# A change to a kernel

A Trainium2 kernel in Tile. Each change is traced through the code before it is run; then its result is given, and at the end why.

## The inputs

From the reference program:

~~~python
D_MODEL = 1024
BATCH = 1
SEQ = 2048
DEPTH = 1
CHUNK = 64
Q_BLOCK = 2 * CHUNK
HEAD_DIM = 64
MIX_WIDTH = D_MODEL
RWKV_WIDTH = MIX_WIDTH // 2
SB_WIDTH = MIX_WIDTH - RWKV_WIDTH
RWKV_HEADS = RWKV_WIDTH // HEAD_DIM
SB_HEADS = SB_WIDTH // HEAD_DIM
DECAY_LORA = 64
AAA_LORA = 64
GATE_LORA = 128
D_FF = 4 * D_MODEL
RMS_EPS = 1e-5
GN_EPS = 64e-5
RWKV_COLS = 3 * RWKV_WIDTH + DECAY_LORA + AAA_LORA + GATE_LORA
SB_COLS = 3 * SB_WIDTH
IN_COLS = RWKV_COLS + SB_COLS
kernel_name = "hybrid_rwkv7_stickbreak_block"
_first_inputs = setup_inputs
_narrow_inputs = setup_inputs
~~~

The reference program's inputs, by name, type and shape:

~~~text
x: float32 [1, 2048, 1024]
ln1_g: float32 [1, 1024]
w_in: float32 [1, 1024, 3328]
tok_mu: float32 [1, 1792]
w0: float32 [1, 512]
w_decay_up: float32 [1, 64, 512]
a0: float32 [1, 512]
w_aaa_up: float32 [1, 64, 512]
w_gate_up: float32 [1, 128, 512]
k_k: float32 [1, 512]
k_a: float32 [1, 512]
r_k: float32 [1, 8, 64]
gn_w: float32 [1, 512]
gn_b: float32 [1, 512]
sb_gain: float32 [1, 512]
w_out: float32 [1, 1024, 1024]
ln2_g: float32 [1, 1024]
w_up: float32 [1, 1024, 4096]
w_down: float32 [1, 4096, 1024]
lnf_g: float32 [1024]
~~~

## The kernel

This version passes the check below. Parts that the changes do not touch are left out, as marked.

~~~python
from contextlib import ExitStack
import numpy as np
import concourse.bass as bass
import concourse.tile as tile
from concourse import mybir
from concourse.masks import make_identity
F32 = mybir.dt.float32
F32R = mybir.dt.float32r
BF16 = mybir.dt.bfloat16
AF = mybir.ActivationFunctionType
ALU = mybir.AluOpType
PS = bass.MemoryType.PSUM
T, D, FF = 2048, 1024, 4096
def split_w(nc,pool,tag,src,shape,name,bufs=2,hi_eng='act',fbufs=None):
# ... lines 15 to 26 left out
def rstd_of(nc,pool,ssq,n,eps,consts,name,shape=[128,1],rt=""):
# ... lines 28 to 32 left out
def norm_T(nc,pool,psT,xt,gb,hT,tt,consts,name,tag='tr',bufs=1,inplace=False,jtag='junk',jbufs=1,xn=None):
# ... lines 34 to 36 left out
    nc.scalar.activation(junk,xt,AF.Square,accum_out=ssq)
    rs=rstd_of(nc,pool,ssq,D,1e-5,consts,name,rt='x')
    if inplace: xn=xt
    elif xn is None: xn=pool.tile([128,1024],F32,tag="xn",name="xn"+name,bufs=bufs)
# ... lines 41 to 48 left out
def stage3(tc,consts,x,ys,w_out,g2,w_up,w_down,gf,gnw,gnb,gaincol,out,x2d,VB=1):
    yd,vrd,bond,gd,sbd=ys
    nc=tc.nc; V=nc.vector; P=nc.gpsimd; A=nc.scalar; TE=nc.tensor
    with ExitStack() as ctx:
        rctx=ExitStack()
        rp=rctx.enter_context(tc.tile_pool(name="s3r",bufs=1,reuse_waits="tile",side="right"))
# ... lines 55 to 58 left out
        sp0=ctx.enter_context(tc.tile_pool(name="s3",bufs=1,reuse_waits="tile"))
        pp=ctx.enter_context(tc.tile_pool(name="p3",bufs=1,reuse_waits="tile",space=PS))
        hTs={}; accs={}
        def mixed(gt,sp,rp):
            n=f"{gt}"; rows=slice(128*gt,128*gt+128)
            yt=rp.tile([128,1024],F32,tag="yin",name="y3_"+n,bufs=2)
            vt=rp.tile([128,512],F32,tag="vin",name="v3_"+n,bufs=VB)
# ... lines 66 to 76 left out
            for k in (2,3,0,1):
                sq=rp.tile([128,4,64],F32,tag="gsq",name=f"gsq{n}{k}",bufs=1)
                A.activation(sq,y8[:,4*k:4*k+4],AF.Square)
                V.tensor_reduce(out=s[:,4*k:4*k+4],in_=sq,op=ALU.add,axis=mybir.AxisListType.X)
            P.tensor_scalar(s[:,0:8],s[:,0:8],1.0/64,64e-5,ALU.mult,ALU.add)
            P.tensor_scalar(s[:,8:16],s[:,8:16],1.0/64,1e-5,ALU.mult,ALU.add)
            P.tensor_tensor(out=s,in0=s,in1=consts['mhalf'][:,0:1].to_broadcast([128,16]),op=ALU.pow)
            V.tensor_tensor(out=y8,in0=y8,in1=per(s),op=ALU.mult)
            v8=vt.rearrange("p (h d) -> p h d",d=64)
            P.tensor_tensor(out=v8,in0=v8,in1=per(bo),op=ALU.mult)
            P.tensor_tensor(out=vt,in0=vt,in1=gnbb,op=ALU.add)
            P.tensor_tensor(out=yr,in0=yr,in1=gnwb,op=ALU.mult)
            V.tensor_tensor(out=yr,in0=yr,in1=vt,op=ALU.add)
# ... lines 90 to 96 stand in the diff
            yh=sp.tile([128,8,128],F32R,tag="yh",name=f"yh{gt}",bufs=2)
            yl=sp.tile([128,8,128],F32R,tag="yl",name=f"yl{gt}",bufs=2)
            for g in range(2):
                ps=pp.tile([128,4,128],F32,tag="tr",name=f"ytr{gt}{g}",bufs=2)
                for j in range(4):
                    TE.transpose(ps[:,j],yt[:,128*(4*g+j):128*(4*g+j+1)],consts['ident'])
                A.copy(yh[:,4*g:4*g+4],ps)
                V.tensor_tensor(out=yl[:,4*g:4*g+4],in0=ps,in1=yh[:,4*g:4*g+4].bitcast(F32),op=ALU.subtract)
            return yh,yl,xt
# ... lines 106 to 112 stand in the diff
                    V.tensor_tensor(out=dst[:,512*n:512*n+512],in0=ps,in1=xt[:,512*n:512*n+512],op=ALU.add)
                    if half and n: nc.sync.dma_start(out=x2d[128*tt:128*tt+128],in_=dst)
        g2b=sp0.tile([128,1024],F32,name="g2b"); nc.sync.dma_start(out=g2b,in_=g2.to_broadcast([128,1024]))
        def new_h(half,b):
            hTs[half,b]=[sp0.tile([128,8,512],F32R,tag=f"hT{b}{k}",name=f"hT{half}{b}{k}") for k in range(2)]
        def up(half,c,sp):
            gs=[]; ws=[]
            for f in range(2):
                ft=2*c+f
                gs.append([sp.tile([128,1024],F32R,tag=f"g{k}{f}",name=f"g{k}{half}{ft}",bufs=2) for k in "hl"])
                ws.append(split_w(nc,mw,"wu",w_up[ft],[128,8,128],f"wu{half}{ft}"))
            for f,b in ([(0,0),(1,0),(0,1),(1,1)] if c==0 else [(0,0),(0,1),(1,0),(1,1)]):
                wh,wl=ws[f]; gh,gl=gs[f]; n=f"{half}{2*c+f}{b}"; bl=slice(512*b,512*b+512)
                hT=hTs[half,b]
                ps=pp.tile([128,512],F32,tag="up",name="up"+n,bufs=3)
                for kt in range(8):
# ... lines 129 to 136 left out
        def down(half,c,gs,sp,after=None):
            ws=[split_w(nc,sp,"wd",w_down[128*(2*c+f):128*(2*c+f)+128],[128,1024],f"wd{half}{2*c+f}",hi_eng='dve') for f in range(2)]
            for tt in range(8):
                for n in range(2):
                    ps=pp.tile([128,512],F32,tag="dn",name=f"dn{half}{c}{tt}{n}",bufs=3)
                    for f in range(2):
                        gh,gl=gs[f]; wh,wl=ws[f]
                        mm3(nc,ps,gh[:,128*tt:128*tt+128],gl[:,128*tt:128*tt+128],wh[:,512*n:512*n+512],wl[:,512*n:512*n+512],f==0,f==1)
                    a=accs[half][tt][:,512*n:512*n+512]
                    V.tensor_tensor(out=a,in0=a,in1=ps,op=ALU.add)
                if after: after(tt)
        def final(half,tt,sp):
            a=accs[half][tt]
            o=sp.tile([128,1024],F32,tag="xn" if tt%2 or not half else "wdf",name=f"fo{half}{tt}",bufs=2)
            ssq=sp.tile([128,2],F32,tag="ssqf",name=f"fssq{half}{tt}",bufs=4)
            for n in range(2):
                sl=slice(512*n,512*n+512)
                A.activation(o[:,sl],a[:,sl],AF.Square,accum_out=ssq[:,n:n+1])
            rs=sp.tile([128,1],F32,tag="rsf",name=f"frs{half}{tt}",bufs=4)
# ... lines 156 to 162 stand in the diff
                    A.activation(o[:,sl],a[:,sl],AF.Copy,scale=rs)
                    P.tensor_tensor(out=o[:,sl],in0=o[:,sl],in1=gfb[:,sl],op=ALU.mult)
                else: V.scalar_tensor_tensor(out=o[:,sl],in0=a[:,sl],scalar=rs,in1=gfb[:,sl],op0=ALU.mult,op1=ALU.mult)
                nc.sync.dma_start(out=out[r0:r0+128,sl],in_=o[:,sl])
        accs[0]=[sp0.tile([128,1024],F32,tag=f"acc{i}",name=f"acc0_{i}") for i in range(8)]
        mw=ctx.enter_context(tc.tile_pool(name="s3u",bufs=1,reuse_waits="tile"))
        with tc.tile_pool(name="s3w",bufs=1,reuse_waits="tile") as wp:
            new_h(0,0)
            woh=[sp0.tile([128,8,512],F32R,tag=f"hT1{n}",name=f"wo{n}") for n in range(2)]
            wo=[[[woh[n][:,kt] for kt in range(8)] for n in range(2)],wol]
            for n,k in [(n,k) for n in range(2) for k in range(4)]:
# ... lines 174 to 200 left out
        gfb=ctx.enter_context(tc.tile_pool(name="s3g",bufs=1,reuse_waits="tile",side="right")).tile([128,1024],F32,name="gfb"); nc.sync.dma_start(out=gfb,in_=gf.to_broadcast([128,1024]))
        with tc.tile_pool(name="s3m",bufs=1,reuse_waits="tile") as mp:
            for c in range(16):
                gs=up(0,c,mp)
                if c==15:
                    for b in range(2):
                        new_h(1,b)
                        for tt in range(4):
                            xt=mp.tile([128,1024],F32,tag="xn",name=f"x2r{b}{tt}",bufs=2)
                            nc.sync.dma_start(out=xt,in_=x2d[128*(4*b+tt):128*(4*b+tt)+128])
                            norm_T(nc,mp,pp,xt,g2b,hTs[1,b],tt,consts,f"m1{b}{tt}",inplace=True)
                down(0,c,gs,mp,after=(lambda tt: final(0,tt,mp)) if c==15 else None)
            accs[1]=[sp0.tile([128,1024],F32,tag=f"acc{i}",name=f"acc1_{i}") for i in range(8)]
            for i in range(8): nc.sync.dma_start(out=accs[1][i],in_=x2d[128*i:128*i+128])
            for c in range(16):
                gs=up(1,c,mp)
                down(1,c,gs,mp,after=(lambda tt: final(1,tt,mp)) if c==15 else None)
def mk_consts(tc,cp):
    nc=tc.nc
    c={}
# ... lines 221 to 256 stand in the diff
                V_.tensor_tensor_scan(E[:,h,o:513][:,::-1],s[:,h,o:513][:,::-1],pad.to_broadcast([128,W+1]),init,ALU.mult,ALU.bypass)
# ... lines 258 to 265 stand in the diff
                if c0>=2*u+2: continue
                tr=pt.tile([128,2,256],F32,tag="tr",name=f"tr{n}{kt}{u}",bufs=2)
                for h in range(2):
                    for i in range(c0,2*u+2):
                        ga,o=gas[i]
                        TE.transpose(tr[:,h,128*(i-2*u):128*(i-2*u)+128],ga[:,h,o+128*kt:o+128*kt+128],consts['ident'])
                th=sp.tile([128,2,256],F32,tag="th",name=f"th{n}{kt}{u}",bufs=g['TH'])
                q=slice(128*(c0-2*u),256); qq=slice(128*c0,256*u+256)
                cnt[1]+=1
                if cnt[1]%8 in g['DV']: V_.tensor_copy(out=th[:,:,q],in_=tr[:,:,q])
                else: A.copy(th[:,:,q],tr[:,:,q])
                for h in range(2):
                    TE.matmul(OT[64*h:64*h+64,qq],lhsT=V[:,kt,64*h:64*h+64],rhs=th[:,h,q],start=j==b and kt==0 and u==0,stop=j==0 and kt==3 and u==1,skip_group_check=True)
        def finish(b,hp,OT):
            n=f"{b}{hp}"
            ots=sp.tile([128,512],F32,tag="ots",name="ots"+n,bufs=2)
            V_.tensor_copy(out=ots,in_=OT)
            o=pt.tile([128,4,128],F32,tag="tr",name="o"+n,bufs=2)
            for i in range(4): TE.transpose(o[:,i],ots[:,128*i:128*i+128],consts['ident'])
            osb=sp.tile([128,4,128],F32,tag="osb",name="osb"+n,bufs=2)
            A.copy(osb,o)
            nc.sync.dma_start(out=sbd[512*b:512*b+512,128*hp:128*hp+128].rearrange("(i p) d -> p i d",i=4),in_=osb)
        late=[None]
        def step(new):
# ... lines 290 to 310 stand in the diff
    m=cp.tile([128,128],F32R,name="cmask"); c['cmask']=m
    nc.gpsimd.memset(m.bitcast(F32),0.0)
    nc.gpsimd.affine_select(m,m.bitcast(F32),pattern=[[-1,128]],base=0,channel_multiplier=1,compare_op=ALU.is_gt,fill=-1e30)
C_DEC=float(np.exp(-0.5))
def rw_consts(tc,cp,c,smalls,wd,wa):
    nc=tc.nc
    sm=cp.tile([128,34],F32,name="smalls"); nc.sync.dma_start(out=sm,in_=smalls[:,0:34])
    c['mu']=sm[:,0:14]
    c['omu']=cp.tile([128,14],F32,name="omu"); nc.vector.tensor_scalar(c['omu'],sm[:,0:14],-1.0,1.0,ALU.mult,ALU.add)
    hv=cp.tile([128,16],F32,name="halves"); nc.vector.tensor_scalar_mul(hv,sm[:,14:30],0.5)
    c['w0h']=hv[:,0:4]; c['a0h']=hv[:,4:8]; c['kkh']=hv[:,8:12]; c['kah']=hv[:,12:16]; c['kk']=sm[:,22:26]
    c['kar']=cp.tile([128,4],F32,name="kar"); nc.vector.tensor_scalar(c['kar'],hv[:,12:16],-1.0,1.0,ALU.mult,ALU.add)
    c['sel']=cp.tile([128,2],F32,name="sel"); nc.vector.memset(c['sel'],0.0)
    nc.vector.memset(c['sel'][0:64,0:1],1.0); nc.vector.memset(c['sel'][64:128,1:2],1.0)
    c['selrk']=cp.tile([128,4,2],F32,name="selrk")
    for pr in range(4): nc.vector.tensor_scalar_mul(c['selrk'][:,pr],c['sel'],sm[:,30+pr:31+pr])
# ... lines 327 to 341 left out
    c['last']=cp.tile([128,14],F32,name="last"); nc.vector.memset(c['last'],0.0)
def inproj_h(nc,sp,pp,w_in,ct,hT,name,bufs=3,fb=2,WB=(2,2,2),c_hp=None):
    ps=pp.tile([128,512],F32,tag="mm",name=f"ip{name}",bufs=bufs)
    for hv in range(2):
# ... lines 346 to 352 left out
        for k in range(4):
            kt=4*hv+k
            mm3(nc,ps,wh[:,k],wl[:,k],hT[0][:,kt],hT[1][:,kt],kt==0,kt==7)
    return ps
def sb_proj(nc,sp,pp,w_in,kd,qd,vd,b,hT,c,pairs,inproj,tb=3):
    for pr in pairs:
        n=f"{b}{pr}"
        for ct,dst in ((18,kd),(14,qd)):
            ps=inproj(nc,sp,pp,w_in,ct+pr,hT,f"s{ct}"+n,bufs=tb)
            t=sp.tile([128,512],F32,tag="stg",name=f"qk{ct}"+n,bufs=c["SB"])
            with c['hp']():
                if ct==18: nc.scalar.copy(t,ps)
                else: nc.vector.tensor_copy(out=t,in_=ps)
            nc.sync.dma_start(out=dst[pr][:,512*b:512*b+512],in_=t)
        ps=inproj(nc,sp,pp,w_in,22+pr,hT,"sv"+n,bufs=tb)
        vt=sp.tile([128,512],F32,tag="stg",name="vt"+n,bufs=c["SB"])
        with c['hp'](): nc.scalar.copy(vt,ps)
        ps=pp.tile([128,4,128],F32,tag="mm",name="vT"+n,bufs=tb)
        for tt in range(4):
            nc.tensor.transpose(ps[:,tt],vt[:,128*tt:128*tt+128],c['ident'])
# ... lines 373 to 387 stand in the diff
        def t256(tag,name,bufs=TB): return sp.tile([128,256],F32,tag=tag,name=name,bufs=bufs)
        def shifted(ct,hT,n,tag,bufs,halves=False):
            ps=inproj_h(nc,sp,pp,w_in,ct,hT,n,WB=WB,c_hp=hp)
            with hp():
              pm=sp.tile([128,513],F32,tag="pm",name="pm"+n,bufs=2)
              P.tensor_copy(out=pm[:,0:1],in_=c['last'][:,ct:ct+1])
              A.activation(pm[:,1:513],ps,AF.Copy,scale=c['mu'][:,ct:ct+1])
              P.tensor_copy(out=c['last'][:,ct:ct+1],in_=pm[:,512:513])
              r=[]
              w=256 if halves else 512
              for i in range(512//w):
                o=sp.tile([128,w],F32,tag=tag,name=f"{tag}{n}{i}",bufs=bufs)
                V.scalar_tensor_tensor(out=o,in0=ps[:,w*i:w*i+w],scalar=c['omu'][:,ct:ct+1],in1=pm[:,w*i:w*i+w],op0=ALU.mult,op1=ALU.add)
# ... lines 401 to 407 stand in the diff
            rs,ks,vs=(t[:,tk] for t in rkv)
            uv=pp.tile([128,2,256],F32,tag="t",name="u"+n,bufs=3); u=uv[:,0]; vt=uv[:,1].rearrange("p (c d) -> p c d",d=128)
            as_=pp.tile([128,264],F32,tag="t",name="a"+n,bufs=3); a=as_[:,0:256]; st=as_[:,256:264].rearrange("p (c j) -> p c j",j=2)
            TE.matmul(u,lhsT=c['wda'][0:64,128*pr:128*pr+128],rhs=LW[0:64,tk],start=True,stop=True)
            TE.matmul(a,lhsT=c['wda'][64:128,128*pr:128*pr+128],rhs=LW[64:128,tk],start=True,stop=True)
            sg=t256("sg","sg"+n); A.activation(sg,u,AF.Tanh,scale=0.5,bias=c['w0h'][:,pr:pr+1])
            V.tensor_scalar(sg,sg,0.5,0.5,ALU.mult,ALU.add)
            ta=t256("ta","ta"+n); A.activation(ta,a,AF.Tanh,scale=0.5,bias=c['a0h'][:,pr:pr+1])
            V.tensor_tensor_scan(sg,c['smask'],sg,0.0,ALU.mult,ALU.add)
            Dt=sp.tile([128,4,65],F32,tag="Dt",name="Dt"+n,bufs=TB)
            V.memset(Dt[:,:,0:1],1.0)
            A.activation(Dt[:,:,1:65],sg.rearrange("p (c t) -> p c t",t=64),AF.Exp,scale=-C_DEC)
            V.tensor_copy(out=DC[:,:,pr],in_=Dt[:,:,64])
            Di=sg; A.activation(Di,sg,AF.Exp,scale=C_DEC)
            sq=t256("sq","sq"+n,1); A.activation(sq,ks,AF.Square,scale=c['kk'][:,pr:pr+1])
            for ch in range(4):
                ab=64 if ch%2==0 else 0
                TE.matmul(st[ab:ab+64,ch],lhsT=sq[:,64*ch:64*ch+64],rhs=c['sel'],start=True,stop=True)
            for e in range(2):
                ab=64 if e==0 else 0
                V.tensor_scalar_max(rnb[ab:ab+64,e::2],st[ab:ab+64,e::2],1e-24)
                V.reciprocal(rnb[ab:ab+64,e::2],rnb[ab:ab+64,e::2])
            km=t256("km","km"+n); V.tensor_scalar(km,ta,c['kah'][:,pr:pr+1],c['kar'][:,pr:pr+1],ALU.mult,ALU.add)
# ... lines 431 to 437 stand in the diff
            V.tensor_tensor(out=AR[:,:,0:4:3],in0=v4(rs),in1=D4[:,:,:,1:65],op=ALU.mult)
            rk=rs; P.tensor_tensor(out=rk,in0=rs,in1=km,op=ALU.mult)
            V.scalar_tensor_tensor(out=AR[:,:,1:3],in0=v4(kkh),scalar=-2.0,in1=D4[:,:,:,0:64],op0=ALU.mult,op1=ALU.mult)
            V.tensor_tensor(out=BK[:,:,0:4:3],in0=v4(km),in1=v4(Di),op=ALU.mult)
# ... lines 442 to 450 stand in the diff
            rk,AR,BK,rnb=first
            bt=pp.tile([128,2,2],F32,tag="t",name="bt"+n,bufs=3)
# ... lines 453 to 459 stand in the diff
                    TE.matmul(p1[j][:,ch],lhsT=BK[64*j:64*j+64,ch//2,2*(ch%2):2*(ch%2)+2],rhs=AR[64*j:64*j+64,ch//2,2*(ch%2):2*(ch%2)+2],start=True,stop=True)
# ... lines 461 to 466 stand in the diff
                    ab=64 if e==0 else 0
                    for q in range(2):
                        o=ab+32*q
                        (P.tensor_copy if ASE=='p' else A.copy)(out=AS[o:o+32,cc],in_=P1[cc][o:o+32,e,:,o:o+32])
            nc.sync.dma_start(out=scr['A'][b][hf][pr].rearrange("c p t -> p c t"),in_=AS.rearrange("p c j t -> p (c j) t"))
            bsv=BK.rearrange("p c (e h) t -> p (c e) (h t)",e=2); BS=BK.rearrange("p c (e h) t -> p (c e) h t",e=2)
            P.tensor_tensor(out=bsv,in0=bsv,in1=DC[:,:,pr:pr+1].to_broadcast([128,4,128]),op=ALU.mult)
# ... lines 474 to 551 stand in the diff
            hT=[sp.tile([128,8,512],F32R,tag=f"hT{k}",name=f"hT{b}{k}",bufs=1) for k in range(2)]
            for tt in range(4):
                gt=4*b+tt; tk=slice(128*tt,128*tt+128); xs=[]
                ssq=sp.tile([128,2],F32,tag="ssq",name=f"ssq{gt}",bufs=4)
                for g in range(2):
                    xt=t512("rr" if tt<2 else "kk",f"x1_{gt}{g}",4); xs.append(xt)
                    with tc.high_priority(offset=6000 if gt==0 else 4000) if b==0 else ExitStack():
                        nc.sync.dma_start(out=xt,in_=x[128*gt:128*gt+128,512*g:512*g+512])
                    with tc.high_priority(offset=HH):
                        junk=sp.tile([128,512],BF16,tag="junk",name=f"junk{gt}{g}",bufs=1)
                        A.activation(junk,xt,AF.Square,accum_out=ssq[:,g:g+1])
                with tc.high_priority(offset=HH):
                    rs=sp.tile([128,1],F32,tag="rsx",name=f"rs{gt}",bufs=4)
                    P.tensor_tensor(out=rs,in0=ssq[:,0:1],in1=ssq[:,1:2],op=ALU.add)
                    P.tensor_scalar(rs,rs,1.0/D,1e-5,ALU.mult,ALU.add)
# ... lines 567 to 575 left out
        def lora(b,hT):
            LW=shifted(12,hT,f"w{b}","LW",LB)
            A.activation(LW[0:64],LW[0:64],AF.Tanh)
            return LW
        def pair(b,hT,pr):
            return (shifted(pr,hT,f"r{b}{pr}","rr",4),shifted(4+pr,hT,f"k{b}{pr}","kk",4),shifted(8+pr,hT,f"v{b}{pr}","vv",4))
        def gate(b,hT):
            GT=shifted(13,hT,f"g{b}","stg",SB)
            A.activation(GT,GT,AF.Tanh,scale=0.5)
            P.tensor_scalar(GT,GT,0.5,0.5,ALU.mult,ALU.add)
            wgs=t512("stg",f"wg{b}",SB); nc.sync.dma_start(out=wgs,in_=wg)
            for tt in range(4):
                g=pp.tile([128,512],F32,tag="mm",name=f"g{b}{tt}",bufs=3)
                TE.matmul(g,lhsT=GT[:,128*tt:128*tt+128],rhs=wgs,start=True,stop=True)
                gs=t512("stg",f"gs{b}{tt}",SB)
                A.copy(gs,g)
                nc.sync.dma_start(out=gd[512*b+128*tt:512*b+128*tt+128],in_=gs)
# ... lines 593 to 624 stand in the diff
    nc = tc.nc
    with ExitStack() as ctx:
        cp = ctx.enter_context(tc.tile_pool(name="c", bufs=1))
        dp = ctx.enter_context(tc.tile_pool(name="dr", bufs=1, space=bass.MemoryType.DRAM))
        c = mk_consts(tc, cp)
        dram = lambda name, shape: dp.tile(shape, F32, name=name)
        kd, qd = dram("kd", [4, 128, T]), dram("qd", [4, 128, T])
        vd = [dram(f"vd{h}", [128, 16, 128]) for h in range(4)]
        scr = {k: [[dram(f"scr{k}{b}{h}", [4, 4, 128, 32]) for h in range(2)] for b in range(4)] for k in "AX"}
        yd, vrd, gd, sbd = (dram(n, [T, 512]) for n in ("yd", "vrd", "gd", "sbd"))
        bond = dram("bond", [T, 8])
        x2d = dram("x2d", [T // 2, D])
# ... lines 637 to 646 stand in the diff
def by_column_tile(w):
    k, n = w.shape
    return np.ascontiguousarray(w.reshape(k // 128, 128, n // 128, 128).transpose(2, 1, 0, 3))
def kernel(**inputs):
    import concourse.bacc as bacc
    from concourse.bass_utils import run_bass_kernel_spmd
    i = {k: np.asarray(v) for k, v in inputs.items()}
    arrays = {
        "x": i["x"][0],
        "smalls": np.concatenate([columns(i[k]) for k in ("tok_mu", "w0", "a0", "k_k", "k_a", "r_k", "sb_gain")], axis=1),
        "w_in": by_column_tile(i["w_in"][0]),
        "wd": i["w_decay_up"][0],
        "wa": i["w_aaa_up"][0],
        "wg": i["w_gate_up"][0],
# ... lines 661 to 677 left out
~~~

## The check

Each version is built for the chip and then run in the instruction-level simulator with its race detector on. The run must end, and the outputs must be finite and agree with the reference within bounds. A version can fail by a data race, a semaphore race, a deadlock, NaN or inf, wrong values, a read of memory that it has not written, or a refusal by the build. The simulator fills memory that was never written with NaN and refuses most reads of bytes that still belong to an earlier tile. Tile gives a tile its slot at its first write; tiles of one tag take their slots in the order in which the code first writes them, while other ready work may be reordered; a deadlock over slots is found when the kernel is built.

## Change 1, to the kernel above

~~~diff
--- before.py
+++ after.py
@@ -90,7 +90,7 @@
             V.tensor_tensor(out=yr,in0=yr,in1=gt_,op=ALU.mult)
             return yt
         def prep(half,tt,sp,rp):
-            gt=half*8+tt
+            gt=8-half*8+tt
             yt=mixed(gt,sp,rp)
             xt=rp.tile([128,1024],F32,tag="xin",name=f"x3_{gt}",bufs=2)
             nc.sync.dma_start(out=xt,in_=x[128*gt:128*gt+128])
@@ -106,7 +106,7 @@
         def outproj(half,tiles,wo):
             for n in range(2):
                 for tt,(yh,yl,xt) in tiles:
-                    gt=half*8+tt; dst=xt if half else accs[0][tt]
+                    gt=8-half*8+tt; dst=xt if half else accs[0][tt]
                     ps=pp.tile([128,512],F32,tag="dn",name=f"op{gt}{n}",bufs=3)
                     for kt in range(8):
                         mm3(nc,ps,yh[:,kt],yl[:,kt],wo[0][n][kt],wo[1][:,kt,512*n:512*n+512],kt==0,kt==7)
@@ -156,7 +156,7 @@
             P.tensor_tensor(out=rs,in0=ssq[:,0:1],in1=ssq[:,1:2],op=ALU.add)
             P.tensor_scalar(rs,rs,1.0/D,1e-5,ALU.mult,ALU.add)
             P.tensor_tensor(out=rs,in0=rs,in1=consts['mhalf'],op=ALU.pow)
-            r0=1024*half+128*tt
+            r0=1024*(1-half)+128*tt
             for n in range(2):
                 sl=slice(512*n,512*n+512)
                 if n and tt<7:
@@ -221,36 +221,40 @@
     c['ident']=cp.tile([128,128],F32,name="ident"); make_identity(nc,c['ident'])
     c['mhalf']=cp.tile([128,1],F32,name="mhalf"); nc.gpsimd.memset(c['mhalf'],-0.5)
     return c
-def stage2(tc,consts,kd,qd,vd,sbd,cfg=None):
+def stage2(tc,consts,kd,qd,vd,sbd,rw,scr,vrd,yd,cfg=None):
     nc=tc.nc; V_=nc.vector; A=nc.scalar; P=nc.gpsimd; TE=nc.tensor
-    g=dict(GA=9,E=6,TH=4,QB=3,DV=(1,4,7))
+    g=dict(GA=8,E=6,TH=4,QB=2,DV=(1,4,7),KV=4,CB=3)
     g.update(cfg or {})
     with ExitStack() as ctx:
         sp=ctx.enter_context(tc.tile_pool(name="s2",bufs=1,reuse_waits="tile"))
         pz=ctx.enter_context(tc.tile_pool(name="p2z",bufs=1,reuse_waits="tile",space=PS))
         pp=ctx.enter_context(tc.tile_pool(name="p2",bufs=1,reuse_waits="tile",space=PS))
         pt=ctx.enter_context(tc.tile_pool(name="p2t",bufs=1,reuse_waits="tile",space=PS,side="right"))
+        pc=ctx.enter_context(tc.tile_pool(name="p2c",bufs=1,reuse_waits="tile",space=PS,side="right"))
         keeps=[sp.tile([128,2,513],F32,name=f"keep{i}") for i in range(2)]
         for k in keeps: P.memset(k[:,:,512:513],1.0)
         pad=pp.tile([128,1],F32,name="pad"); V_.memset(pad,0.0)
-        kv={}; cnt=[0,0]
-        def load(hp,j):
-            K=sp.tile([128,512],F32,name=f"K{hp}{j}"); V=sp.tile([128,4,128],F32,name=f"V{hp}{j}")
+        cnt=[0,0]
+        def load(b,hp,j):
+            n=f"{b}{hp}{j}"
+            K=sp.tile([128,512],F32,tag="K",name="K"+n,bufs=g['KV']); V=sp.tile([128,4,128],F32,tag="V",name="V"+n,bufs=g['KV'])
             nc.sync.dma_start(out=K,in_=kd[hp][:,512*j:512*j+512])
             nc.sync.dma_start(out=V,in_=vd[hp][:,4*j:4*j+4])
-            kv[hp,j]=(K,V)
-        def front(b,hp,j,Q,carry,i):
-            n=f"{b}{hp}{j}"; K=kv[hp,j][0]
+            return K,V
+        def front(b,hp,j,Q,K,carry,i):
+            n=f"{b}{hp}{j}"
             W=128*(i+1) if j==b else 512; o=512-W
-            z=pz.tile([128,2,512],F32,tag="z",name=f"z{n}{i}",bufs=2)
-            for h in range(2):
-                TE.matmul(z[:,h,0:W],lhsT=Q[64*h:64*h+64,128*i:128*i+128],rhs=K[64*h:64*h+64,0:W],start=True,stop=j<b,skip_group_check=True)
-            if j==b:
-                for h in range(2): TE.matmul(z[:,h,W-128:W],lhsT=consts['identr'],rhs=consts['cmask'],start=False,stop=True,skip_group_check=True)
             s=keeps[cnt[0]%2]; cnt[0]+=1
-            A.activation(s[:,:,o:512],z[:,:,0:W],AF.Sigmoid,scale=-0.125)
             ga=sp.tile([128,2,512],F32,tag="ga",name=f"ga{n}{i}",bufs=g['GA'])
-            A.activation(ga[:,:,o:512],z[:,:,0:W],AF.Sigmoid,scale=0.125)
+            for c0 in range(0,W,256):
+                w=min(256,W-c0); last=j==b and c0+w==W
+                z=pz.tile([128,2,256],F32,tag="z",name=f"z{n}{i}{c0}",bufs=2)
+                for h in range(2):
+                    TE.matmul(z[:,h,0:w],lhsT=Q[64*h:64*h+64,128*i:128*i+128],rhs=K[64*h:64*h+64,c0:c0+w],start=h==0,stop=not last and h==1,skip_group_check=True)
+                if last:
+                    for h in range(2): TE.matmul(z[:,h,w-128:w],lhsT=consts['identr'],rhs=consts['cmask'],start=False,stop=h==1,skip_group_check=True)
+                A.activation(s[:,:,o+c0:o+c0+w],z[:,:,0:w],AF.Sigmoid,scale=-0.125)
+                A.activation(ga[:,:,o+c0:o+c0+w],z[:,:,0:w],AF.Sigmoid,scale=0.125)
             E=sp.tile([128,2,513],F32,tag="E",name=f"E{n}{i}",bufs=g['E'])
             for h in range(2):
                 init=1.0 if j==b else carry[i][h]
@@ -258,8 +262,8 @@
             P.tensor_tensor(out=ga[:,:,o:512],in0=ga[:,:,o:512],in1=E[:,:,o+1:513],op=ALU.mult)
             carry[i]=[E[:,h,o:o+1] for h in range(2)]
             return ga,o
-        def back(b,hp,j,gas,OT,kt):
-            n=f"{b}{hp}{j}"; V=kv[hp,j][1]
+        def back(b,hp,j,V,gas,OT,kt):
+            n=f"{b}{hp}{j}"
             i0=kt if j==b else 0; q0=128*i0
             for u in range(2):
                 c0=max(i0,2*u)
@@ -290,21 +294,91 @@
             prev,late[0]=late[0],new
             for i in range(4):
                 if new:
-                    b,hp,j,Q,carry,gas,st=new
-                    gas.append(front(b,hp,j,Q,carry,i))
+                    b,hp,j,Q,K,V,carry,gas,st=new
+                    gas.append(front(b,hp,j,Q,K,carry,i))
                 if prev:
-                    b,hp,j,Q,carry,gas,st=prev
+                    b,hp,j,Q,K,V,carry,gas,st=prev
                     if j==b and i==0: st.append(pp.tile([128,512],F32,tag="OT",name=f"OT{b}{hp}",bufs=1))
-                    back(b,hp,j,gas,st[0],i)
+                    back(b,hp,j,V,gas,st[0],i)
                     if j==0 and i==3: finish(b,hp,st[0])
-        for b in range(4):
-            for hp in range(4):
-                load(hp,b)
-                Q=sp.tile([128,512],F32,tag="Q",name=f"Q{b}{hp}",bufs=g['QB'])
-                nc.sync.dma_start(out=Q,in_=qd[hp][:,512*b:512*b+512])
-                carry=[None]*4; st=[]
-                for j in range(b,-1,-1): step((b,hp,j,Q,carry,[],st))
-        step(None)
+                yield
+        def attention():
+            for b in range(4):
+                for hp in range(4):
+                    Q=sp.tile([128,512],F32,tag="Q",name=f"Q{b}{hp}",bufs=g['QB'])
+                    nc.sync.dma_start(out=Q,in_=qd[hp][:,512*b:512*b+512])
+                    carry=[None]*4; st=[]
+                    for j in range(b,-1,-1): yield from step((b,hp,j,Q,*load(b,hp,j),carry,[],st))
+            yield from step(None)
+        S=sp.tile([128,4,128],F32,name="S"); V_.memset(S,0.0)
+        def fetch(b,hf,cc):
+            n=f"{b}{hf}{cc}"; r=rw[b][hf]; t0=512*b+256*hf+128*cc
+            AR=sp.tile([128,4,4,64],F32,tag="AR",name="ARc"+n,bufs=g['CB']); nc.sync.dma_start(out=AR.rearrange("p r e t -> p r (e t)"),in_=r["AR"][:,cc])
+            P1=sp.tile([128,4,2,2,128],F32,tag="P1",name="P1c"+n,bufs=g['CB']); nc.sync.dma_start(out=P1.rearrange("p r e j t -> p r (e j t)"),in_=r["P1"][:,cc])
+            BT=sp.tile([128,4,2,2,64],F32,tag="BT",name="BTc"+n,bufs=g['CB']); nc.sync.dma_start(out=BT.rearrange("p r e j t -> p r (e j t)"),in_=r["BT"][:,cc])
+            UV=sp.tile([128,2,8,64],F32,tag="UV",name="UVc"+n,bufs=g['CB'])
+            for e in range(2): nc.sync.dma_start(out=UV[64*e:64*e+64,e].rearrange("p h d -> p (h d)"),in_=vrd[t0+64*e:t0+64*e+64])
+            return AR,P1,BT,UV
+        def chain(b,hf,got,XT):
+            DC=consts['DC'][:,b,hf]
+            for ch in range(4):
+                n=f"{b}{hf}{ch}"; e=ch%2; cc=ch//2
+                ab=64 if e==0 else 0; vb=64-ab
+                cr=vb; ca=ab
+                if e==0:
+                    AR,P1,BT,UV=got[cc]
+                    W=pc.tile([128,8,64],F32,tag="ws",name="W"+n,bufs=1)
+                    for h in range(8):
+                        for e2 in range(2):
+                            a2=64-64*e2; v2=64-a2
+                            TE.matmul(W[a2:a2+64,h],lhsT=P1[v2:v2+64,h//2,e2,h%2,a2:a2+64],rhs=UV[v2:v2+64,e2,h],start=True,stop=True)
+                    Ws=sp.tile([128,8,64],F32,tag="Ws",name="Ws"+n,bufs=1)
+                    A.copy(Ws,W)
+                    yield
+                X=pc.tile([128,4,2,64],F32,tag="X",name="Xp"+n,bufs=1)
+                for r in range(4):
+                    TE.matmul(X[:,r],lhsT=AR[:,r,2*e:2*e+2],rhs=S[:,r],start=r==0,stop=False,skip_group_check=True)
+                SD=sp.tile([128,4,64],F32,tag="SD",name="SD"+n,bufs=1)
+                for j in range(2):
+                    P.tensor_tensor(out=SD[64*j:64*j+64],in0=S[64*j:64*j+64,:,64*j:64*j+64],in1=DC[64*j:64*j+64,ch].unsqueeze(2).to_broadcast([64,4,64]),op=ALU.mult)
+                R=sp.tile([128,8,64],F32,tag="R",name="R"+n,bufs=1)
+                X=X.rearrange("p r j d -> p (r j) d")
+                Up=pc.tile([128,8,64],F32,tag="ws",name="Up"+n,bufs=1)
+                for q in range(2):
+                    o=ab+32*q
+                    if q:
+                        for h in range(8):
+                            TE.matmul(X[o:o+32,h],lhsT=P1[ab:ab+32,h//2,e,h%2,ca+32:ca+64],rhs=UV[ab:ab+32,e,h],start=False,stop=False,skip_group_check=True)
+                    V_.tensor_tensor(out=R[o:o+32],in0=X[o:o+32],in1=Ws[o:o+32],op=ALU.add)
+                    for h in range(8):
+                        TE.matmul(Up[o:o+32,h],lhsT=XT[o:o+32,h//2,2*cc+h%2],rhs=R[o:o+32,h],start=True,stop=True,skip_group_check=True)
+                    A.copy(UV[o:o+32,e],Up[o:o+32])
+                    yield
+                Sp=pc.tile([128,4,64],F32,tag="ws",name="Sp"+n,bufs=1)
+                for h in range(8):
+                    j=h%2
+                    TE.matmul(Sp[64*j:64*j+64,h//2],lhsT=BT[:,h//2,e,j],rhs=UV[:,e,h],start=h<2,stop=True,skip_group_check=True)
+                for j in range(2):
+                    V_.tensor_tensor(out=S[64*j:64*j+64,:,64*j:64*j+64],in0=SD[64*j:64*j+64],in1=Sp[64*j:64*j+64],op=ALU.add)
+                yield
+                for h in range(8):
+                    TE.matmul(X[vb:vb+64,h],lhsT=P1[:,h//2,e,h%2,cr:cr+64],rhs=UV[:,e,h],start=False,stop=h==7,skip_group_check=True)
+                if e==0: ysb=sp.tile([128,8,64],F32,tag="ysb",name="ysb"+n,bufs=2)
+                A.copy(ysb[vb:vb+64],X[vb:vb+64])
+                if e:
+                    t0=512*b+256*hf+128*cc
+                    nc.sync.dma_start(out=yd[t0:t0+128],in_=ysb.rearrange("p h d -> p (h d)"))
+                yield
+        def recurrence():
+            for b in range(4):
+                for hf in range(2):
+                    XT=sp.tile([128,4,4,32],F32,tag="XT",name=f"XT{b}{hf}",bufs=2)
+                    nc.sync.dma_start(out=XT.rearrange("p r c t -> p (r c) t"),in_=scr['X'][b][hf].rearrange("r c p t -> p (r c) t"))
+                    yield from chain(b,hf,[fetch(b,hf,cc) for cc in range(2)],XT)
+        both=[attention(),recurrence()]
+        while both:
+            for gen in list(both):
+                if next(gen,0)==0: both.remove(gen)
 def sb_consts(tc,cp,c):
     nc=tc.nc
     c['identr']=cp.tile([128,128],F32R,name="identr"); nc.vector.tensor_copy(out=c['identr'],in_=c['ident'])
@@ -373,15 +447,11 @@
         t=sp.tile([128,4,128],F32,tag="stg",name="vs"+n,bufs=c["SB"])
         with c['hp'](): nc.vector.tensor_copy(out=t,in_=ps)
         nc.sync.dma_start(out=vd[pr][:,4*b:4*b+4],in_=t)
-def stage1(tc,c,x,w_in,kd,qd,vd,scr,yd,vrd,bond,gd,wg,g1,NH=8,NC=16,TB=1,WB=(2,2,2),SBP=(0,1,2,3),SB=5,LB=1,HP=800,ORD="0g1shxy",ORD3="01xsgy",HH=400,ASE='a',YB=1):
+def stage1(tc,c,x,w_in,kd,qd,vd,scr,rw,vrd,bond,gd,wg,g1,TB=2,WB=(4,3,3),SBP=(0,1,2,3),SB=5,LB=2,HP=800,ORD="0g1sh",ORD3="01sg",HH=400,ASE='a'):
     nc=tc.nc; V=nc.vector; A=nc.scalar; P=nc.gpsimd; TE=nc.tensor
-    with ExitStack() as late:
-        early=ExitStack()
-        pool=lambda st,name,**k: st.enter_context(tc.tile_pool(name=name,bufs=1,reuse_waits="tile",**k))
-        c1q=pool(late,"s1c1",side="right"); pc=pool(late,"p1c",space=PS,side="right")
-        cqs=[pool(early,"s1c0",side="right"),c1q]
-        sp=pool(early,"s1"); pp=pool(early,"p1",space=PS)
-        S=c1q.tile([128,4,128],F32,name="S"); V.memset(S,0.0)
+    with ExitStack() as ctx:
+        pool=lambda name,**k: ctx.enter_context(tc.tile_pool(name=name,bufs=1,reuse_waits="tile",**k))
+        sp=pool("s1"); pp=pool("p1",space=PS)
         hp=lambda: tc.high_priority(offset=HP) if HP else ExitStack()
         c['hp']=hp; c['SB']=SB
         def t512(tag,name,bufs=1,dt=F32): return sp.tile([128,512],dt,tag=tag,name=name,bufs=bufs)
@@ -401,7 +471,7 @@
                 r.append(o)
             return r if halves else r[0]
         ucnt=[0]
-        def unit(b,hf,pr,rkv,LW,UV,DC,bon):
+        def unit(b,hf,pr,rkv,LW,DC):
             n=f"{b}{hf}{pr}"
             rnb=c['rnb'][ucnt[0]%3]; ucnt[0]+=1
             tk=slice(256*hf,256*hf+256)
@@ -431,7 +501,7 @@
             V.tensor_tensor(out=km,in0=km,in1=ks,op=ALU.mult)
             kkh=ks; P.tensor_scalar(kkh,ks,c['kkh'][:,pr:pr+1],1.0,ALU.mult,ALU.mult)
             V.scalar_tensor_tensor(out=ta,in0=ta,scalar=1.0,in1=kkh,op0=ALU.add,op1=ALU.mult)
-            AR=cqs[hf].tile([128,2,4,64],F32,tag="AR",name="AR"+n,bufs=NH//2)
+            AR=sp.tile([128,2,4,64],F32,tag="AR",name="AR"+n,bufs=3)
             BK=sp.tile([128,2,4,64],F32,tag="BK",name="BK"+n,bufs=2)
             v4=lambda t: t.rearrange("p (c e t) -> p c e t",e=2,t=64)
             D4=Dt.rearrange("p (c e) t -> p c e t",e=2)
@@ -442,9 +512,11 @@
             P.tensor_tensor(out=BK[:,:,1:3],in0=v4(ta),in1=v4(Di),op=ALU.mult)
             for i in range(2):
                 TE.transpose(vt[:,i],vs[:,128*i:128*i+128],c['ident'])
-            for cc in range(2):
-                for e in range(2):
-                    A.copy(UV[cc][64*e:64*e+64,e,2*pr:2*pr+2],vt[64*e:64*e+64,cc])
+            vk=sp.tile([128,2,128],F32,tag="vk",name="vk"+n,bufs=2)
+            A.copy(vk,vt)
+            t0=512*b+256*hf
+            nc.sync.dma_start(out=vrd[t0:t0+256,128*pr:128*pr+128].rearrange("(c p) d -> p c d",c=2),in_=vk)
+            nc.sync.dma_start(out=rw[b][hf]["AR"][:,:,pr],in_=AR.rearrange("p c e t -> p c (e t)"))
             return rk,AR,BK,rnb
         def unit2(b,hf,pr,first,DC,bon):
             n=f"{b}{hf}{pr}"
@@ -453,7 +525,7 @@
             for i in range(2):
                 TE.matmul(bt[:,i],lhsT=rk[:,128*i:128*i+128],rhs=c['selrk'][:,pr],start=True,stop=True)
             A.copy(bon[:,:,2*pr:2*pr+2],bt)
-            P1=[cqs[hf].tile([128,2,2,128],F32,tag="P1",name=f"P1{n}{cc}",bufs=NC//2) for cc in range(2)]
+            P1=[sp.tile([128,2,2,128],F32,tag="P1",name=f"P1{n}{cc}",bufs=4) for cc in range(2)]
             p1=[pp.tile([128,4,128],F32,tag="t",name=f"p1{n}{j}",bufs=3) for j in range(2)]
             for ch in range(4):
                 for j in range(2):
@@ -461,6 +533,7 @@
             for ch in range(4):
                 for j in range(2):
                     V.scalar_tensor_tensor(out=P1[ch//2][:,ch%2,j],in0=p1[j][:,ch],scalar=rnb[:,ch,j:j+1],in1=c[f'pm{ch%2}'],op0=ALU.mult,op1=ALU.mult)
+            for cc in range(2): nc.sync.dma_start(out=rw[b][hf]["P1"][:,cc,pr],in_=P1[cc].rearrange("p e j t -> p (e j t)"))
             AS=sp.tile([128,2,2,32],F32,tag="AS",name="AS"+n,bufs=1)
             for cc in range(2):
                 for e in range(2):
@@ -474,78 +547,26 @@
             bk=pp.tile([128,4,128],F32,tag="t",name="bk"+n,bufs=3)
             for ch in range(4):
                 TE.transpose(bk[:,ch],BS[:,ch],c['ident'])
-            BT=[cqs[hf].tile([128,2,2,64],F32,tag="BT",name=f"BT{n}{cc}",bufs=NC//2) for cc in range(2)]
+            BT=[sp.tile([128,2,2,64],F32,tag="BT",name=f"BT{n}{cc}",bufs=4) for cc in range(2)]
             for cc in range(2):
                 V.tensor_tensor(out=BT[cc].rearrange("p c j d -> p (c j) d"),in0=bk[:,2*cc:2*cc+2].rearrange("p c (j d) -> p (c j) d",j=2),in1=rnb[:,2*cc:2*cc+2].rearrange("p c j -> p (c j)").unsqueeze(2).to_broadcast([128,4,64]),op=ALU.mult)
-            return AR,BT,P1
+                nc.sync.dma_start(out=rw[b][hf]["BT"][:,cc,pr],in_=BT[cc].rearrange("p c j d -> p (c j d)"))
         def solve(b,hf):
             n=f"{b}{hf}"
-            Am=cqs[0].tile([128,32,32],F32,tag="Am",name="Am"+n,bufs=1)
+            Am=sp.tile([128,32,32],F32,tag="Am",name="Am"+n,bufs=2)
             for k in range(2):
                 nc.sync.dma_start(out=Am[64*k:64*k+64],in_=scr['A'][b][hf].rearrange("r c (b i) t -> (r c b) i t",i=32))
-            X=cqs[0].tile([128,16,32],F32,tag="Xs",name="Xs"+n,bufs=1)
+            X=sp.tile([128,16,32],F32,tag="Xs",name="Xs"+n,bufs=2)
             P.memset(X,0.0)
             xf=X.rearrange("p j t -> p (j t)")
             for k in range(2): P.memset(xf[64*k:64*k+64,16*k:512:33],1.0)
-            tm=cqs[0].tile([128,16,32],F32,tag="tm",name="tm"+n,bufs=1)
+            tm=sp.tile([128,16,32],F32,tag="tm",name="tm"+n,bufs=1)
             for i in range(31):
                 m=min(i+1,16); sh=[128,m,31-i]
                 V.tensor_tensor(out=tm[:,0:m,i+1:],in0=Am[:,i,i+1:].unsqueeze(1).to_broadcast(sh),in1=X[:,0:m,i:i+1].to_broadcast(sh),op=ALU.mult)
                 V.tensor_tensor(out=X[:,0:m,i+1:],in0=X[:,0:m,i+1:],in1=tm[:,0:m,i+1:],op=ALU.add)
             for k in range(2):
                 nc.sync.dma_start(out=scr['X'][b][hf].rearrange("r c (b j) t -> (r c b) j t",j=32)[:,16*k:16*k+16],in_=X[64*k:64*k+64])
-            XT=c1q.tile([128,4,4,32],F32,tag="XT",name="XT"+n,bufs=2)
-            nc.sync.dma_start(out=XT.rearrange("p r c t -> p (r c) t"),in_=scr['X'][b][hf].rearrange("r c p t -> p (r c) t"))
-            return XT
-        def chain(b,hf,units,UV,XT,DC,bon):
-            for ch in range(4):
-                n=f"{b}{hf}{ch}"; e=ch%2; cc=ch//2
-                ab=64 if e==0 else 0; vb=64-ab
-                cr=vb; ca=ab
-                if e==0:
-                    W=pc.tile([128,8,64],F32,tag="ws",name="W"+n,bufs=1)
-                    for h in range(8):
-                        for e2 in range(2):
-                            a2=64-64*e2; v2=64-a2
-                            TE.matmul(W[a2:a2+64,h],lhsT=units[h//2][2][cc][v2:v2+64,e2,h%2,a2:a2+64],rhs=UV[cc][v2:v2+64,e2,h],start=True,stop=True)
-                    Ws=c1q.tile([128,8,64],F32,tag="Ws",name="Ws"+n,bufs=1)
-                    A.copy(Ws,W)
-                X=pc.tile([128,4,2,64],F32,tag="X",name="Xp"+n,bufs=1)
-                for r in range(4):
-                    TE.matmul(X[:,r],lhsT=units[r][0][:,cc,2*e:2*e+2],rhs=S[:,r],start=r==0,stop=False,skip_group_check=True)
-                SD=c1q.tile([128,4,64],F32,tag="SD",name="SD"+n,bufs=1)
-                for j in range(2):
-                    P.tensor_tensor(out=SD[64*j:64*j+64],in0=S[64*j:64*j+64,:,64*j:64*j+64],in1=DC[64*j:64*j+64,ch].unsqueeze(2).to_broadcast([64,4,64]),op=ALU.mult)
-                R=c1q.tile([128,8,64],F32,tag="R",name="R"+n,bufs=1)
-                X=X.rearrange("p r j d -> p (r j) d")
-                Up=pc.tile([128,8,64],F32,tag="ws",name="Up"+n,bufs=1)
-                for q in range(2):
-                    o=ab+32*q
-                    if q:
-                        for h in range(8):
-                            P1=units[h//2][2]
-                            TE.matmul(X[o:o+32,h],lhsT=P1[cc][ab:ab+32,e,h%2,ca+32:ca+64],rhs=UV[cc][ab:ab+32,e,h],start=False,stop=False,skip_group_check=True)
-                    V.tensor_tensor(out=R[o:o+32],in0=X[o:o+32],in1=Ws[o:o+32],op=ALU.add)
-                    for h in range(8):
-                        TE.matmul(Up[o:o+32,h],lhsT=XT[o:o+32,h//2,2*cc+h%2],rhs=R[o:o+32,h],start=True,stop=True,skip_group_check=True)
-                    A.copy(UV[cc][o:o+32,e],Up[o:o+32])
-                Sp=pc.tile([128,4,64],F32,tag="ws",name="Sp"+n,bufs=1)
-                for h in range(8):
-                    j=h%2; BT=units[h//2][1]
-                    TE.matmul(Sp[64*j:64*j+64,h//2],lhsT=BT[cc][:,e,j],rhs=UV[cc][:,e,h],start=h<2,stop=True,skip_group_check=True)
-                for j in range(2):
-                    V.tensor_tensor(out=S[64*j:64*j+64,:,64*j:64*j+64],in0=SD[64*j:64*j+64],in1=Sp[64*j:64*j+64],op=ALU.add)
-                for h in range(8):
-                    P1=units[h//2][2]
-                    TE.matmul(X[vb:vb+64,h],lhsT=P1[cc][:,e,h%2,cr:cr+64],rhs=UV[cc][:,e,h],start=False,stop=h==7,skip_group_check=True)
-                if e==0: ysb=c1q.tile([128,8,64],F32,tag="ysb",name="ysb"+n,bufs=YB)
-                A.copy(ysb[vb:vb+64],X[vb:vb+64])
-                if e:
-                    t0=512*b+256*hf+128*cc
-                    nc.sync.dma_start(out=yd[t0:t0+128],in_=ysb.rearrange("p h d -> p (h d)"))
-                    for k in range(2):
-                        nc.sync.dma_start(out=vrd[t0+64*k:t0+64*k+64],in_=UV[cc][64*k:64*k+64,k].rearrange("p h d -> p (h d)"))
-                    nc.sync.dma_start(out=bond[t0:t0+128],in_=bon[:,cc])
         g1b=sp.tile([128,1024],F32,name="g1b")
         with tc.high_priority(offset=5000): nc.sync.dma_start(out=g1b,in_=g1.to_broadcast([128,1024]))
         def make_h(b):
@@ -593,32 +614,27 @@
         sbp=lambda b,hT: sb_proj(nc,sp,pp,w_in,kd,qd,vd,b,hT,c,SBP,lambda *a,**k: inproj_h(*a,WB=WB,c_hp=hp,**k))
         sbpp=lambda b,hT,pr: sb_proj(nc,sp,pp,w_in,kd,qd,vd,b,hT,c,pr,lambda *a,**k: inproj_h(*a,WB=WB,c_hp=hp,**k))
         def half(b,hf,LW,rkv,hT=None):
-            DC=c1q.tile([128,4,4],F32,tag="DC",name=f"DC{b}{hf}",bufs=2)
-            bon=c1q.tile([128,2,8],F32,tag="bon",name=f"bon{b}{hf}",bufs=2)
-            UV=[cqs[hf].tile([128,2,8,64],F32,tag="UV",name=f"UV{b}{hf}{cc}",bufs=2) for cc in range(2)]
-            fs=[]; us=[]
+            DC=c['DC'][:,b,hf]
+            bon=sp.tile([128,2,8],F32,tag="bon",name=f"bon{b}{hf}",bufs=2)
+            fs=[]
             for pr in range(5):
                 if pr<4:
                     if hf==0: rkv.append(pair(b,hT,pr))
-                    fs.append(unit(b,hf,pr,rkv[pr],LW,UV,DC,bon))
-                if pr>0: us.append(unit2(b,hf,pr-1,fs[pr-1],DC,bon))
-            XT=solve(b,hf)
-            return lambda: chain(b,hf,us,UV,XT,DC,bon)
+                    fs.append(unit(b,hf,pr,rkv[pr],LW,DC))
+                if pr>0: unit2(b,hf,pr-1,fs[pr-1],DC,bon)
+            t0=512*b+256*hf
+            nc.sync.dma_start(out=bond[t0:t0+256].rearrange("(c p) h -> p c h",c=2),in_=bon)
+            solve(b,hf)
         nh=make_h(0)
         for b in range(4):
             hT=nh
             LW=lora(b,hT); rkv=[]; st={}
             def do(k):
-                if k=='0': st['c0']=half(b,0,LW,rkv,hT)
-                elif k=='1': st['c1']=half(b,1,LW,rkv)
+                if k=='0': half(b,0,LW,rkv,hT)
+                elif k=='1': half(b,1,LW,rkv)
                 elif k=='g': gate(b,hT)
                 elif k=='s': sbp(b,hT)
-                elif k in 'abcd': sbpp(b,hT,('abcd'.index(k),))
                 elif k=='h': st['h']=make_h(b+1) if b<3 else None
-                elif k=='x': st['c0']()
-                elif k=='y':
-                    if b==3: early.close()
-                    st['c1']()
             for k in (ORD if b<3 else ORD3): do(k)
             nh=st.get('h')
 def hybrid_block(tc, x, smalls, w_in, wd, wa, wg, g1, g2, gnw, gnb, w_out, w_up, w_down, gf, out):
@@ -637,10 +653,12 @@
         sb_consts(tc, cp, c)
         c["gain"] = cp.tile([128, 4], F32, name="gain")
         nc.sync.dma_start(out=c["gain"], in_=smalls[:, 34:38])
+        c["DC"] = cp.tile([128, 4, 2, 4, 4], F32, name="DC")
+        rw = [[{"AR": dram(f"ar{b}{h}", [128, 2, 4, 256]), "P1": dram(f"p1{b}{h}", [128, 2, 4, 512]), "BT": dram(f"bt{b}{h}", [128, 2, 4, 256])} for h in range(2)] for b in range(4)]
         with tc.tile_pool(name="c1", bufs=1, reuse_waits="tile") as c1:
             rw_consts(tc, c1, c, smalls, wd, wa)
-            stage1(tc, c, x, w_in, kd, qd, vd, scr, yd, vrd, bond, gd, wg, g1)
-        stage2(tc, c, kd, qd, vd, sbd)
+            stage1(tc, c, x, w_in, kd, qd, vd, scr, rw, vrd, bond, gd, wg, g1)
+        stage2(tc, c, kd, qd, vd, sbd, rw, scr, vrd, yd)
         stage3(tc, c, x, (yd, vrd, bond, gd, sbd), w_out, g2, w_up, w_down, gf, gnw, gnb, c["gain"], out, x2d)
 def columns(a):
     return np.asarray(a).reshape(-1, 128).T
~~~

### Trace

1. Hunks in order.
- `prep`, `outproj`: `gt=8-half*8+tt`. `final`: `r0=1024*(1-half)+128*tt`. Row indices only.
- `stage2` head: new arguments, GA 8, QB 2, KV 4, CB 3, new PSUM pool `p2c`.
- `load`: K and V become tags with 4 slots, reloaded per (b,hp,j).
- `front`: `z` goes from [128,2,512] to [128,2,256], in a `c0` loop with `start=h==0`.
- `back`, `step`: V is passed in; `step` and `attention` become generators.
- New in stage 2: `S`, `fetch` (AR, P1, BT, UV, 3 slots each), `chain`, `recurrence` (XT, 2 slots).
- `stage1`: pools merged, TB 2, WB (4,3,3), LB 2, the chain removed.
- `unit`, `unit2`: AR, P1, BT stored to DRAM `rw`; `vk` stored to `vrd`.
- `solve`: tiles move to `sp`, the XT load leaves.
- `half`: `DC=c['DC'][:,b,hf]`, `bond` stored for 256 rows.
- `hybrid_block`: `c["DC"]` and the `rw` DRAM tiles.

2. Does the half swap stay consistent? half=0 gives gt 8..15 and r0=1024+128*tt; half=1 gives gt 0..7 and r0=128*tt. `x2d[128*tt:...]` is written in `outproj` for half 1 and read in the `c==15` block and into `accs[1]`, so it holds rows 0..1023 and ends at `out` rows 0..1023. The indices agree. The callers in lines 174 to 200 are left out.

3. PSUM in stage 2, 8 banks of 2 KiB per partition. Before: `z` 2×512×4 = 4096 B, 2 banks × 2 = 4; `pad` 1; `OT` 1; `tr` 2; total 8. After: `z` 2×256×4 = 2048 B, 1 bank × 2 = 2; `pad` 1; `OT` 1; `tr` 2; `ws` 1 (8×64×4 = 2048 B); `X` 1. Total 8, which fits exactly.

4. The new `z` layout. `z[:,0,0:w]` covers bytes 0..1023 and `z[:,1,0:w]` bytes 1024..2047 of one bank. Before, h=0 and h=1 each had a bank of their own. First trip b=0, hp=0, j=0, i=0: W=128, c0=0, w=128, last true.
- h=0: `lhsT=Q[0:64,0:128]`, `rhs=K[0:64,0:128]`, output on partitions 0..127, columns 0..127, start true.
- h=1: `lhsT=Q[64:128,0:128]`, `rhs=K[64:128,0:128]`, output on partitions 0..127, columns 256..383, start false.

Are the accumulate flags right? The h=0 start clears the bits of the whole bank on all four quadrants. h=1 finds its columns clear and overwrites. The two `cmask` matmuls at `w-128:w` add onto set bits. The arithmetic holds, also for i=2 (W=384: chunks 256, then 128 with last) and j<b (256, 256, no mask).

5. Do the two score matmuls of step 4 collide? Their operands start on partition 0 and on partition 64, with K=64 each, so they are different row tiles. The Trainium skill, TensorE: Matmul & The Clock Gate, states that the row position follows the operands' start partition and that matmuls on distinct row groups run concurrently, starting a few ns apart. The Trainium skill, PSUM — Partial Sum Buffer, states that different row tiles may not access one bank at once, that software must synchronise them, and that two such writes into one bank × quadrant raise the collision error. Both matmuls write the same bank on quadrants 0 to 3. They are adjacent on the TensorE queue: `for h in range(2): TE.matmul(z[:,h,0:w],...)`. No other engine's instruction stands between them. Tile gives two TensorE instructions queue order only, with no semaphore. Start and end in program order do not keep the writes from overlapping in time. This is a bank conflict in every `front` call, from the first one on.

6. Does the moved chain carry the same pattern? In `W`, e2=0 reads rows 0..63 and writes partitions 64..127; e2=1 reads rows 64..127 and writes 0..63, so the quadrants differ. `Up[o:o+32]` uses row tile o into quadrant o. The q=1 `X[o:o+32]` matmuls use row tile ab into quadrant ab+32. `V_.tensor_tensor(out=R[...],in0=X[o:o+32],...)` of q=0 reads that bank first, and Tile orders the cross-engine pair by bank. No second conflict arises here.

7. Slot rotation of fetch, 3 slots. Half (0,0) takes slots 0 and 1. Half (0,1) takes slot 2 for cc=0, and its cc=1 waits for the release of (0,0) cc=0, whose readers are chunks 0 and 1 of the earlier chain. Those precede in code and need nothing later. `ws` runs W → `Ws` copy → Up → `UV` copies → Sp → `S` add, each released before the next first write. K with 4 slots is released after its four `front` calls, V one step later in `back`; two or three are live. `ga`: 4 previous plus 4 new = 8, and the next step's first `front` reuses a slot whose `back` ended in the step before. `E`: 4 carries, 6 slots, unchanged. No cycle appears.

8. Written before read.
- `rw[b][hf]["AR"][:,:,pr]` [128,2,256] is written for pr 0..3; the read `[:,cc]` is [128,4,256], matching `p r (e t)`.
- `P1` `[:,cc,pr]` holds 512 and `BT` 256 elements, for both cc and all pr.
- `vrd[t0:t0+256,128*pr:...]` covers all 512 columns over four pr; token 128c+p equals `vt[p,c]`, as the old store gave.
- `UV[64*e:64*e+64,e]` comes from the DMA. The other half, `UV[o:o+32,e]` with o=ab, ab+32, is written by the copies before the full-partition reads `UV[:,e,h]` in `Sp` and in the last `X` matmul.
- `c['DC'][:,b,hf][:,:,pr]` is written in `unit` for every pr, in the long-lived pool `c`.
- `bond` rows t0+128c+p match `bon[:,c]`.
- `scr['X']` is written in `solve` and read in `recurrence` through a DRAM tile.
Every new read has its writer.

9. Generator loop. A bare `yield` returns None, and `None==0` is false; exhaustion returns the default 0 and removes the generator. Both streams are traced in full, `step(None)` included.

10. SBUF in stage 2, per partition: keeps 8.2 KB, K and V 16 KiB, ga 32 KiB, E 24.6 KB, th 8 KiB, Q, ots, osb 12 KiB, AR 12, P1 24, BT 12, UV 12 KiB, S, Ws, R 6, SD 1, ysb 4, XT 4 KiB. About 176 KiB plus constants, more than 5 KiB below 208. The stage 1 total cannot be formed, since the weight tiles sized by WB are allocated in left-out lines. The operands stay legal: `A.copy(vk,vt)` is ScalarE from PSUM, and `P.tensor_tensor(out=SD...)` touches SBUF only.

11. Weighing. Indices, flags, slots and first writes close. One fault stands: step 5, the h=0 and h=1 score matmuls from row tiles 0 and 64 writing one bank × quadrant of `z` with no wait. It occurs on every schedule, at the first `front` of stage 2. A space refusal in stage 1 is possible but is not shown by the printed lines, so it ranks below. The version is expected to fail by a PSUM bank conflict.

Verdict before the run: it fails with a data race (chance of passing: 14 in 100).

### Result

The version failed with a data race.

~~~text
PsumBankConflict: PSUM bank conflict (core 0): PE WRITE(z00000_8732) and the earlier PE WRITE(z00000_8732) both use PSUM bank 0, partitions 0-31, and nothing orders them: the earlier instruction is PE instruction #3409 and engine PE is only synchronized with PE instructions through #3408. PSUM collision: two Tensor Engine matmuls from different row tiles (stationary operands at SBUF partitions 0 and 64, tiling mode 64x128) write the same PSUM bank quadrant (partitions 0-127 and 0-127) without ordering. The PE array runs different row tiles of one tiling mode concurrently; on trn2 this is NRT error 1004 (PSUM_COLLISION) at 4 or more fp32 columns per matmul and silently wrong sums at 1-2 columns.
Prior Instruction I-8733 :  PE Matmult wait:S[Activation_49]>=863 out=[dt.float32@z00000_8732_set:[[512, 128], [1, 128]]] in=[dt.float32@K000_8727_set:[[512, 64], [1, 128]], dt.float32@Q00_8725_set:[[512, 64], [1, 128]]] start_tensor_calc=True stop_tensor_calc=False tile_size=(64, 128) tile_position=(0, 0) 
Current Instruction I-8734 :  PE Matmult out=[dt.float32@z00000_8732_set+256:[[512, 128], [1, 128]]] in=[dt.float32@K000_8727_set+32768:[[512, 64], [1, 128]], dt.float32@Q00_8725_set+32768:[[512, 64], [1, 128]]] start_tensor_calc=False stop_tensor_calc=False tile_size=(64, 128) tile_position=(64, 0) 
~~~

## Trying a fix

Step 5 found it: I-8733 and I-8734 are the h=0 and h=1 matmuls into `z00000`, row tiles 0 and 64, one bank, offset 256. A repair must give each head its own bank within the two banks that step 3 leaves `z`: one [128,512] tile per head, two slots.

~~~diff
--- before.py
+++ after.py
@@ -247,13 +247,10 @@
             s=keeps[cnt[0]%2]; cnt[0]+=1
             ga=sp.tile([128,2,512],F32,tag="ga",name=f"ga{n}{i}",bufs=g['GA'])
-            for c0 in range(0,W,256):
-                w=min(256,W-c0); last=j==b and c0+w==W
-                z=pz.tile([128,2,256],F32,tag="z",name=f"z{n}{i}{c0}",bufs=2)
-                for h in range(2):
-                    TE.matmul(z[:,h,0:w],lhsT=Q[64*h:64*h+64,128*i:128*i+128],rhs=K[64*h:64*h+64,c0:c0+w],start=h==0,stop=not last and h==1,skip_group_check=True)
-                if last:
-                    for h in range(2): TE.matmul(z[:,h,w-128:w],lhsT=consts['identr'],rhs=consts['cmask'],start=False,stop=h==1,skip_group_check=True)
-                A.activation(s[:,:,o+c0:o+c0+w],z[:,:,0:w],AF.Sigmoid,scale=-0.125)
-                A.activation(ga[:,:,o+c0:o+c0+w],z[:,:,0:w],AF.Sigmoid,scale=0.125)
+            for h in range(2):
+                z=pz.tile([128,512],F32,tag="z",name=f"z{n}{i}{h}",bufs=2)
+                TE.matmul(z[:,0:W],lhsT=Q[64*h:64*h+64,128*i:128*i+128],rhs=K[64*h:64*h+64,0:W],start=True,stop=j<b,skip_group_check=True)
+                if j==b: TE.matmul(z[:,W-128:W],lhsT=consts['identr'],rhs=consts['cmask'],start=False,stop=True,skip_group_check=True)
+                A.activation(s[:,h,o:512],z[:,0:W],AF.Sigmoid,scale=-0.125)
+                A.activation(ga[:,h,o:512],z[:,0:W],AF.Sigmoid,scale=0.125)
             E=sp.tile([128,2,513],F32,tag="E",name=f"E{n}{i}",bufs=g['E'])
             for h in range(2):
~~~

Each `z` tile now holds one head in 512×4 = 2048 bytes, one bank, and two slots keep the PSUM total at 8 banks. The two row tiles write different banks, and a slot's next score matmul waits for the sigmoids that read it. The mask matmul spans all 128 rows and follows one head's scores, as in the passing kernel. The main risk is a second fault later in the interleaved recurrence or in stage 3, which the early stop hid. Chance of passing: 76 in 100.

The patched version passed the check.

The run passed in the simulator, with no chip run, so it confirms one bank per head and shows no second fault in the recurrence or stage 3. The patch cures the fault: `z` keeps two banks, and the chain's `ws` and `X` stay. It gives up the 256-column chunks and the shared sigmoid calls; a head's next scores wait for both sigmoids on that slot. Separate banks are not the only possible repair, as "must" suggests: a wait between the two matmuls would also order them.

## Why change 1 failed

The deciding rule comes from the Trainium skill, PSUM — Partial Sum Buffer: two TensorE writes from different row tiles of one tiling mode into one bank × quadrant need a wait or an explicit drain. Disjoint columns and `start=h==0` do not supply one.

The original kernel issued the same pair, protected by `[128,2,512]`: `z[:,1]` starts at byte 2048, in the next bank.

A chip would meet the fault too: page and message both give error 1004 from 4 fp32 columns per matmul, and these write 128.

The trace in hindsight. Step 5 decided it, on step 4's layout. One sum is loose: step 10 adds figures in KB and in KiB, and its "About 176 KiB" recounts to 179,264 B, about 175 KiB, with no effect.

Step 2 rested on left-out callers, and step 10 could not sum stage 1. The failing version was built and ran into stage 2, which settles the space doubt. The patched version keeps the half swap, the `ws` rotation, the fetch slots and the DRAM round trips, and its pass bears out steps 2, 6, 7 and 8 in the simulator.

To carry over. When two matmuls write slices of one 2 KiB bank, as after a PSUM tile is shrunk, compare the start partitions of their operands: different row tiles of one tiling mode writing the same quadrants need separate banks, a wait or an explicit drain, even with disjoint columns and correct accumulate flags.
